# Transposition of the per-layer embedding input moved from the tensor engine and PSUM to blocked DMA loads and a vector-engine transpose

A Trainium2 kernel in raw Bass, reviewed for correctness before it was run.

## The reference

~~~python
import math
import jax, jax.numpy as jnp
from jax import lax
import numpy as np
D_MODEL = 1024
BATCH = 1
SEQ = 2048
DEPTH = 1
PLE_DIM = 256
RWKV_HEADS = 8
RWKV_HEAD_DIM = 64
RWKV_WIDTH = RWKV_HEADS * RWKV_HEAD_DIM
DECAY_LORA = 64
AAA_LORA = 64
MV_LORA = 32
GATE_LORA = 128
LNX_EPS = 64e-5
SWA_Q_HEADS = 8
SWA_KV_HEADS = 2
SWA_HEAD_DIM = 64
SWA_GROUP = SWA_Q_HEADS // SWA_KV_HEADS
SWA_WIDTH = SWA_Q_HEADS * SWA_HEAD_DIM
SWA_KV_WIDTH = SWA_KV_HEADS * SWA_HEAD_DIM
WINDOW = 128
BLOCK = 128
ATTN_SCALE = 1.0 / math.sqrt(SWA_HEAD_DIM)
REL_BUCKETS = 32
REL_MAX_DIST = 128
MIX_WIDTH = RWKV_WIDTH + SWA_WIDTH
D_FF = 4 * D_MODEL
NORM_EPS = 1e-6
RWKV_COLS = 3 * RWKV_WIDTH + DECAY_LORA + AAA_LORA + GATE_LORA
SWA_COLS = SWA_WIDTH + 2 * SWA_KV_WIDTH
IN_COLS = RWKV_COLS + SWA_COLS
kernel_name = "hymba_rwkv7_swa_sink_hybrid"
def rms_norm(x, g):
    xf = x.astype(jnp.float32)
    y = xf * lax.rsqrt(jnp.mean(xf * xf, axis=-1, keepdims=True) + NORM_EPS)
    return (y * g.astype(jnp.float32)).astype(x.dtype)
def token_shift(z, mu):
    prev = jnp.concatenate([jnp.zeros_like(z[:, :1]), z[:, :-1]], axis=1)
    return z + (prev - z) * mu
def t5_causal_bucket(dist):
    max_exact = REL_BUCKETS // 2
    n = jnp.maximum(dist, 0)
    nf = jnp.maximum(n, 1).astype(jnp.float32)
    large = max_exact + (jnp.log(nf / max_exact) / math.log(REL_MAX_DIST / max_exact)
                         * (REL_BUCKETS - max_exact)).astype(jnp.int32)
    large = jnp.minimum(large, REL_BUCKETS - 1)
    return jnp.where(n < max_exact, n, large)
def rwkv7_scan(r, decay, k, v, kk, a):
    def step(state, inp):
        r_t, w_t, k_t, v_t, kk_t, a_t = inp
        sa = jnp.einsum('bhvk,bhk->bhv', state, -kk_t)
        state = (state * w_t[:, :, None, :]
                 + sa[..., None] * (kk_t * a_t)[:, :, None, :]
                 + v_t[..., None] * k_t[:, :, None, :])
        y = jnp.einsum('bhvk,bhk->bhv', state, r_t)
        return state, y
    B, S, H, N = r.shape
    xs = tuple(jnp.swapaxes(t, 0, 1) for t in (r, decay, k, v, kk, a))
    s0 = jnp.zeros((B, H, N, N), jnp.float32)
    _, y = lax.scan(step, s0, xs)
    return jnp.swapaxes(y, 0, 1)
def swa_sink_attention(q, k, v, sinks, rel_bias):
    B, S = q.shape[0], q.shape[1]
    nb = S // BLOCK
    f32 = jnp.float32
    qb = q.astype(f32).reshape(B, nb, BLOCK, SWA_KV_HEADS, SWA_GROUP, SWA_HEAD_DIM)
    kb = k.astype(f32).reshape(B, nb, BLOCK, SWA_KV_HEADS, SWA_HEAD_DIM)
    vb = v.astype(f32).reshape(B, nb, BLOCK, SWA_KV_HEADS, SWA_HEAD_DIM)
    def with_prev(t):
        prev = jnp.concatenate([jnp.zeros_like(t[:, :1]), t[:, :-1]], axis=1)
        return jnp.concatenate([prev, t], axis=2)
    kw, vw = with_prev(kb), with_prev(vb)
    qi = jnp.arange(BLOCK)[:, None] + BLOCK
    ki = jnp.arange(2 * BLOCK)[None, :]
    dist = qi - ki
    blk = jnp.arange(nb)[:, None, None]
    valid = (dist >= 0) & (dist < WINDOW) & (blk * BLOCK + ki[None] - BLOCK >= 0)
    bias = rel_bias.astype(f32)[t5_causal_bucket(dist)]
    bias = jnp.transpose(bias, (2, 0, 1)).reshape(SWA_KV_HEADS, SWA_GROUP, BLOCK, 2 * BLOCK)
    logits = jnp.einsum('bnqhgd,bnkhd->bnhgqk', qb, kw) * ATTN_SCALE + bias
    logits = jnp.where(valid[None, :, None, None], logits, -jnp.inf)
    sink = sinks.astype(f32).reshape(SWA_KV_HEADS, SWA_GROUP)[None, None, :, :, None, None]
    m = jnp.maximum(jnp.max(logits, axis=-1, keepdims=True), sink)
    e = jnp.exp(logits - m)
    probs = e / (jnp.sum(e, axis=-1, keepdims=True) + jnp.exp(sink - m))
    out = jnp.einsum('bnhgqk,bnkhd->bnqhgd', probs, vw)
    return out.reshape(B, S, SWA_WIDTH).astype(q.dtype)
def setup_inputs(seed: int = 0) -> dict:
    key = jax.random.key(seed)
    ks = iter(jax.random.split(key, 40))
    f32 = jnp.float32
    def nrm(shape, scale):
        return jax.random.normal(next(ks), shape, f32) * scale
    def gain(shape):
        return 1.0 + nrm(shape, 0.05)
    L, Lm1 = DEPTH, DEPTH - 1
    return {
        "x": nrm((BATCH, SEQ, D_MODEL), 1.0),
        "p": nrm((DEPTH, BATCH, SEQ, PLE_DIM), 1.0),
        "norm_mix_g": gain((L, D_MODEL)),
        "w_in": nrm((L, D_MODEL, IN_COLS), D_MODEL ** -0.5),
        "mu_shift": jax.random.uniform(next(ks), (L, RWKV_COLS), f32),
        "w0": jax.random.uniform(next(ks), (L, RWKV_WIDTH), f32, -5.0, 0.0),
        "w_up": nrm((L, DECAY_LORA, RWKV_WIDTH), 0.1),
        "a0": nrm((L, RWKV_WIDTH), 0.1),
        "a_up": nrm((L, AAA_LORA, RWKV_WIDTH), 0.5 * AAA_LORA ** -0.5),
        "g_up": nrm((L, GATE_LORA, RWKV_WIDTH), GATE_LORA ** -0.5),
        "vres_down": nrm((Lm1, D_MODEL, MV_LORA), D_MODEL ** -0.5),
        "mu_vres": jax.random.uniform(next(ks), (Lm1, MV_LORA), f32),
        "v0": 1.0 + nrm((Lm1, RWKV_WIDTH), 0.1),
        "vres_up": nrm((Lm1, MV_LORA, RWKV_WIDTH), 0.5 * MV_LORA ** -0.5),
        "k_k": 0.85 + nrm((L, RWKV_WIDTH), 0.05),
        "k_a": 1.0 + nrm((L, RWKV_WIDTH), 0.05),
        "r_k": nrm((L, RWKV_HEADS, RWKV_HEAD_DIM), 0.1),
        "lnx_g": gain((L, RWKV_WIDTH)),
        "lnx_b": nrm((L, RWKV_WIDTH), 0.01),
        "sinks": nrm((L, SWA_Q_HEADS), 1.0),
        "rel_bias": nrm((REL_BUCKETS, SWA_Q_HEADS), 0.5),
        "w_out": nrm((L, MIX_WIDTH, D_MODEL), MIX_WIDTH ** -0.5),
        "norm_mlp_g": gain((L, D_MODEL)),
        "w_ff_up": nrm((L, D_MODEL, D_FF), D_MODEL ** -0.5),
        "w_ff_down": nrm((L, D_FF, D_MODEL), D_FF ** -0.5),
        "ple_proj": nrm((L, PLE_DIM, D_MODEL), PLE_DIM ** -0.5),
        "ple_norm_g": gain((L, D_MODEL)),
        "ple_gate": nrm((L, D_MODEL, D_MODEL), D_MODEL ** -0.5),
        "final_norm_g": gain((D_MODEL,)),
    }
def reference(x, p, norm_mix_g, w_in, mu_shift, w0, w_up, a0, a_up, g_up,
              vres_down, mu_vres, v0, vres_up, k_k, k_a, r_k, lnx_g, lnx_b,
              sinks, rel_bias, w_out, norm_mlp_g, w_ff_up, w_ff_down,
              ple_proj, ple_norm_g, ple_gate, final_norm_g):
    f32 = jnp.float32
    B, S = x.shape[0], x.shape[1]
    H, N = RWKV_HEADS, RWKV_HEAD_DIM
    v_first = None
    for i in range(DEPTH):
        h = rms_norm(x, norm_mix_g[i])
        w_cols = w_in[i]
        if i > 0:
            w_cols = jnp.concatenate([w_cols, vres_down[i - 1]], axis=1)
        z = h @ w_cols
        zs = token_shift(z[..., :RWKV_COLS].astype(f32), mu_shift[i].astype(f32))
        o = np.cumsum([RWKV_WIDTH, RWKV_WIDTH, RWKV_WIDTH, DECAY_LORA, AAA_LORA])
        r, k, v = zs[..., :o[0]], zs[..., o[0]:o[1]], zs[..., o[1]:o[2]]
        xw, xa, xg = zs[..., o[2]:o[3]], zs[..., o[3]:o[4]], zs[..., o[4]:]
        w = -jax.nn.softplus(-(w0[i].astype(f32) + jnp.tanh(xw) @ w_up[i].astype(f32))) - 0.5
        decay = jnp.exp(-jnp.exp(w))
        if i == 0:
            v_first = v
        else:
            zv = token_shift(z[..., IN_COLS:].astype(f32), mu_vres[i - 1].astype(f32))
            v = v + (v_first - v) * jax.nn.sigmoid(v0[i - 1].astype(f32) + zv @ vres_up[i - 1].astype(f32))
        a = jax.nn.sigmoid(a0[i].astype(f32) + xa @ a_up[i].astype(f32))
        g = jax.nn.sigmoid(xg) @ g_up[i].astype(f32)
        kk = (k * k_k[i].astype(f32)).reshape(B, S, H, N)
        kk = kk / jnp.maximum(jnp.linalg.norm(kk, axis=-1, keepdims=True), 1e-12)
        k = k * (1.0 + (a - 1.0) * k_a[i].astype(f32))
        rh, kh, vh = r.reshape(B, S, H, N), k.reshape(B, S, H, N), v.reshape(B, S, H, N)
        y = rwkv7_scan(rh, decay.reshape(B, S, H, N), kh, vh, kk, a.reshape(B, S, H, N))
        ym = jnp.mean(y, axis=-1, keepdims=True)
        yv = jnp.mean(jnp.square(y - ym), axis=-1, keepdims=True)
        y = ((y - ym) * lax.rsqrt(yv + LNX_EPS)).reshape(B, S, RWKV_WIDTH)
        y = (y * lnx_g[i].astype(f32) + lnx_b[i].astype(f32)).reshape(B, S, H, N)
        y = y + jnp.sum(rh * kh * r_k[i].astype(f32), axis=-1, keepdims=True) * vh
        rwkv_out = (y.reshape(B, S, RWKV_WIDTH) * g).astype(x.dtype)
        zq = z[..., RWKV_COLS:RWKV_COLS + SWA_WIDTH].reshape(B, S, SWA_Q_HEADS, SWA_HEAD_DIM)
        zk = z[..., RWKV_COLS + SWA_WIDTH:RWKV_COLS + SWA_WIDTH + SWA_KV_WIDTH].reshape(B, S, SWA_KV_HEADS, SWA_HEAD_DIM)
        zvv = z[..., RWKV_COLS + SWA_WIDTH + SWA_KV_WIDTH:IN_COLS].reshape(B, S, SWA_KV_HEADS, SWA_HEAD_DIM)
        swa_out = swa_sink_attention(zq, zk, zvv, sinks[i], rel_bias)
        x = x + jnp.concatenate([rwkv_out, swa_out], axis=-1) @ w_out[i]
        u = rms_norm(x, norm_mlp_g[i])
        x = x + jnp.square(jax.nn.relu(u @ w_ff_up[i])) @ w_ff_down[i]
        e = rms_norm(p[i] @ ple_proj[i], ple_norm_g[i])
        x = x + e * jax.nn.sigmoid(x @ ple_gate[i])
    return rms_norm(x, final_norm_g)
_drawn_inputs = setup_inputs
def setup_inputs(seed=0):
    import zlib
    import numpy as np
    out = dict(_drawn_inputs(seed))
    spreads = {}
    factors = {'w_up': 3.183,
     'a0': 3.799,
     'k_k': 14.715,
     'k_a': 2.73,
     'lnx_g': 3.455,
     'lnx_b': 30.276,
     'sinks': 8.0,
     'ple_norm_g': 3.36,
     'rel_bias': 3.228}
    for name, (base, spread) in spreads.items():
        noise = np.random.default_rng([zlib.crc32(name.encode()), seed]).standard_normal(out[name].shape)
        drawn = base * np.exp(spread * noise) if base else spread * noise
        out[name] = __import__('jax').numpy.asarray(drawn.astype(out[name].dtype))
    for name, factor in factors.items():
        out[name] = (out[name] * factor).astype(out[name].dtype)
    return out
~~~

## The kernel before

This version passed the check below.

Parts that the change does not touch are left out, as marked.

~~~python
from contextlib import ExitStack
import numpy as np
import concourse.bass as bass
from concourse import mybir
F32 = mybir.dt.float32
F32R = mybir.dt.float32r
ALU = mybir.AluOpType
ACT = mybir.ActivationFunctionType
AX = mybir.AxisListType
P = 128
SEQ, D, PLE, FF = 2048, 1024, 256, 4096
DK = D // P
TILES = SEQ // P
HEADS, HD = 8, 64
RW = HEADS * HD
PAIRS = RW // P
RWT = 14
ZT = 20
CH = 64
BUCKETS = 32
PADC = P
DECAY = float(np.exp(-0.5))
NEG = -1e30
NORM_EPS, LNX_EPS = 1e-6, 64e-5
EXT = 3 * P
HG, HGD = 4, FF // 4
TBK = 512
BLOCKS = SEQ // TBK
TPB = TBK // P
SUB = 32
LEVELS = 5
PV = {}
# ... lines 33 to 37 left out
NPV = _at
CC = {}
# ... lines 40 to 44 left out
NCC = _at
def shape_constants():
# ... lines 47 to 60 left out
    put("chunk_start", np.tile(np.arange(P) % CH != 0, (P, 1)))
# ... lines 62 to 93 left out
NORM_PE = upto("turn", 4)
NORM_DVE = [f"{s}{j}" for j in range(TPB) for s in ("inv", "xn")] + upto("lo", DK)
NORM_ACT = [f"{s}{j}" for j in range(TPB) for s in ("ss", "rms")] + upto("hi", DK)
PROJ_PE = upto("z", ZT)
PROJ_ACT = upto("copy", ZT)
PROJ_DVE = [f"{s}{f}" for f in range(RWT) for s in ("first", "diff", "zs", "keep")]
MIX_PE = (["lora", "gate", "norm", "spread", "bonus", "beta", "alpha", "kappa"] + upto("score", 4) + ["av", "keys", "att0", "mz0", "mz1",
           "mz2", "turn0", "mz3", "pv0", "att1", "mz4", "q", "b", "turn1", "pv1", "uw",
           "sa0", "grow0", "sa1", "grow1", "y_in", "y", "out"])
MIX_ACT = ["tanh", "sig_g", "kk_sq", "sw", "av", "nrm", "kk_wide", "p_inc", "p_inv", "p_exc", "gate", "beta_t", "avt", "vk",
# ... lines 104 to 107 left out
MIX_DVE = (["cum", "ascale", "kk_max", "kk_inv", "v_t", "kk", "alpha", "beta", "rk", "kappa", "ends", "rho", "yb", "alpha_t", "kappa_t"]
           + upto("mask", 4) + ["init", "up0", "m0"] + logits_of(0) + level_of(1) + level_of(2) + probs_of(0) + level_of(3)
           + level_of(4) + logits_of(1) + [f"z{LEVELS}", "inv_t", "inv", "q"] + probs_of(1)
           + ["b", "wT", "sa0", "grow0", "state0", "sa1", "grow1", "state1", "y_sum", "y_mean", "y", "y_var", "y_inv", "y_norm", "rw"])
MIX_POOL = ["kk_raw", "cumx", "kmod", "kka", "xt64", "y_sq", "rw_yb", "rw_gate"]
MIX_STEPS = 26
def per_group(step, tail):
    out = []
    for g in range(HG):
        out += step(g, "up") + (tail if g == HG - 1 else []) + step(g, "down")
    return out
FIN_PE = (each("out", 2, 4) + upto("turn", DK)
          + per_group(lambda g, s: [f"up{g}_{i}" for i in range(8)] if s == "up" else [f"down{g}_{n}_{j}" for n in range(2) for j in range(4)],
                      ["pt"])
          + each("ple", 2, 4) + upto("xt", DK) + each("gate", 2, 4))
FIN_PE.insert(FIN_PE.index("up0_0") + 1, "inv_row")
for _turned, _last in (("turn0", "out1_3"), ("xt0", "ple1_3")):
    FIN_PE.remove(_turned)
    FIN_PE.insert(FIN_PE.index(_last), _turned)
FIN_ACT = (upto("ss0_", 4) + upto("ss1_", 3) + upto("hi", 4) + ["ss1_3"] + [f"hi{k}" for k in range(4, DK)] + ["rms", "inv_row"]
           + per_group(lambda g, s: [f"{s}{g}_{i}" for i in range(8) for s in ("square", "exact")] if s == "up" else [], upto("p_hi", 2))
           + each("e_copy", 2, 4)[:-1] + ["x2_hi0", "e_copy1_3"] + [f"x2_hi{k}" for k in range(1, DK)] + [f"{s}{j}" for s in ("ess", "erms") for j in range(4)]
           + each("sig", 2, 4))
FIN_DVE = (each("out_add", 2, 4) + upto("lo", 4) + ["ss"] + [f"lo{k}" for k in range(4, DK)] + ["inv"]
           + per_group(lambda g, s: [f"{s}{g}_{i}" for i in range(8) for s in ("relu", "h_lo")] if s == "up"
                       else [f"down_add{g}_{n}_{j}" for n in range(2) for j in range(4)], upto("p_lo", 2))
           + upto("x2_lo", DK) + [f"{s}{j}" for j in range(4) for s in ("einv", "e_norm")]
           + [f"{s}{n}_{j}" for n in range(2) for j in range(4) for s in ("gmul", "x_add")])
END_ACT = upto("sum0_", 4) + ["sum1_0", "rms0"] + [f"{s}{j - (s == 'left')}" for j in range(1, 4) for s in ("sum1_", "rms", "left")] + ["left3"]
END_DVE = upto("gained", 4) + ["rest"] + [f"{s}{j}" for j in range(4) for s in ("inv", "right")]
LAST_ACT = upto("fss", 4) + upto("frms", 4)
LAST_DVE = [f"{s}{j}" for j in range(4) for s in ("finv", "fout")]
FIN_CHUNKS = 8 + HG * 16 + 2 + 8
BESIDE_PROJ = (5, 5, 7, 7, 7, 8, 9, 11, 13, 14, 16, 18, 19, 21, 24, 26, 27, 27, 28, 29, 30, 30, 30, 30, 32, 33, 34, 35, 36, 39, 40, 41,
               41, 43, 44, 45, 46, 48, 53, 55, 57, 59, 60, 62, 64, 65, 68, 69, 70, 70, 73, 73, 75, 76, 78, 79, 79, 81, 81, 82, 83, 84,
               85, 86, 86, 87, 88, 89, 89, 89, 89, 89, 89, 89, 89, 89, 91, 92, 93, 93, 95, 96, 97, 99, 99, 100, 101, 101, 103, 105,
               106, 107, 109, 111, 112, 113, 114, 115, 116, 116, 117, 118, 119, 119)
BESIDE_FIN = (1, 2, 3, 4, 4, 6, 6, 8, 12, 13, 14, 17, 19, 21, 24, 26, 27, 29, 30, 31, 32, 33, 33, 34, 36, 38, 38, 39, 41, 42, 42, 44,
# ... lines 146 to 172 left out
STAGES = {}
# ... lines 174 to 177 left out
def finish_layer(nc, x, p, mixT, out, params, consts, ple_g, final_g, w_out, w_up, w_down, w_ple, w_gate, first_block):
# ... lines 179 to 181 left out
    with ExitStack() as ctx:
        sb = lambda n, s, d=F32: ctx.enter_context(nc.sbuf_tensor(n, s, d))
        sem = lambda n: ctx.enter_context(nc.semaphore(n))
        ps = ctx.enter_context(nc.psum_tensor("ps", [P, 8, 512], F32))
        par, con = sb("par", [P, NPV]), sb("con", [P, NCC])
        raw = raw_f[:, :, :, :].rearrange("p s k f -> p (s k f)").rearrange("p (r c) -> p r c", r=4)
        w_hi, w_lo = sb("w_hi", [P, 2, 1024], F32R), sb("w_lo", [P, 2, 1024], F32R)
        act_hi, act_lo = sb("act_hi", [P, DK, TBK], F32R), sb("act_lo", [P, DK, TBK], F32R)
        h_hi, h_lo = sb("h_hi", [P, DK, TBK], F32R), sb("h_lo", [P, DK, TBK], F32R)
        e, xr = stage_f, sb("x", [P, TPB, D])
        inv_row = e[:, 0, 0:TBK]
        tmp = sb("tmp", [P, 2, 512])
        line = sb("line", [P, 2 * (TBK + 4)])
        zraw = line[:, :].rearrange("p (a t) -> p a t", a=2)
        pin, gain = line[:, 0:D].rearrange("p (j d) -> p j d", j=TPB), line[:, 0:D]
        edge = sb("edge", [P, RWT])
        stat = sb("stat", [P, 6, TPB])
        eps, lnx_eps = sb("eps", [P, 1]), sb("lnx_eps", [P, 1])
        ones = sb("ones", [P, P])
        bias, sink = sb("bias", [P, HEADS, 2 * P]), sb("sink", [P, HEADS])
        lora, gup = sb("lora", [P, RW]), sb("gup", [P, RW])
        ln = sb("ln", [P, 2, PAIRS])
        omka = sb("omka", [P, PAIRS])
        zs = sb("zs", [P, RWT, P])
        qT, kvT = sb("qT", [P, PAIRS, P]), sb("kvT", [P, 2, 2 * P])
        work = sb("work", [P, 7, RW])
        four = lambda i: work[:, i, :].rearrange("p (f t) -> p f t", f=PAIRS)
# ... lines 209 to 265 left out
        CONSTS = 7
        proj_chunk = lambda b, f: b * ZT + f
        fin_chunk = lambda b, i: BLOCKS * ZT + b * FIN_CHUNKS + i
        LAST_CHUNK = fin_chunk(BLOCKS - 1, FIN_CHUNKS - 1)
# ... lines 270 to 289 left out
        with nc.Block() as block:
            @block.sync
            def _(sp):
# ... lines 293 to 302 left out
                def load_x_tiles(b):
                    for j in range(TPB) if b else (0, 2):
                        if b:
                            sp.wait_ge(*norm_dve.done(b - 1, f"xn{j}"))
                        sp.dma_start(xr[:, j, :], x[b * TBK + j * P:b * TBK + (j + 1) * P, :]).then_inc(x_tile_in[j], 16)
                def stored_z(t):
                    for s in range(2):
                        sp.wait_ge(z_stored[s], 16 * (ZT // 2) * (t // TPB + 1))
                def load_qkv(t):
                    stored_z(t)
# ... lines 313 to 321 left out
                def load_v(t):
                    stored_z(t)
                    for i in range(P // SUB):
                        cols = slice(PADC + t * P + i * SUB, PADC + t * P + (i + 1) * SUB)
                        sp.dma_start(kappa_t[sub32(i), :].rearrange("d (b t) -> d b t", t=SUB),
                                     zT[8:12, :, cols].rearrange("f (b d) t -> d (f b) t", d=SUB)).then_inc(v_in, 16)
                def load_h(b):
                    sp.wait_ge(rw_stored, 16 * TPB * (b + 1))
                    sp.wait_ge(att_stored, 16 * TPB * (b + 1))
                    sp.wait_ge(*(fin_pe.done(b - 1, f"down{HG - 1}_1_3") if b else proj_pe.done(2, f"z{ZT - 1}")))
                    sp.dma_start(h_lo[:, :, :].bitcast(F32), mixT[:, :, b * TBK:(b + 1) * TBK].rearrange("k p t -> p k t")).then_inc(h_in, 16)
                def norm(b):
                    load_x_tiles(b)
# ... lines 335 to 339 left out
                def proj(b):
                    for f in range(ZT):
# ... lines 342 to 345 left out
                        sp.wait_ge(*(proj_dve.done(b, f"zs{f}") if f < RWT else proj_act.done(b, f"copy{f}")))
                        sp.dma_start(zT[f, :, PADC + b * TBK:PADC + (b + 1) * TBK], tmp[:, f % 2, :]).then_inc(z_stored[f % 2], 16)
                        if b == BLOCKS - 1 and f == 15:
                            load_h(0)
# ... lines 350 to 376 left out
                def fin(b):
# ... lines 378 to 382 left out
                    for i in range(8):
                        chunk()
                        yield
                        if i == 0:
                            if b:
                                sp.wait_ge(*fin_dve.done(b - 1, "x_add1_3"))
                            else:
                                sp.wait_ge(*norm_dve.done(BLOCKS - 1, "xn3"))
                            sp.dma_start(xr[:, :, :], x[b * TBK:(b + 1) * TBK, :].rearrange("(j p) d -> p j d", p=P)).then_inc(x_in, 16)
                        if i == 5:
                            if b:
                                store_out(b - 1)
                            else:
                                sp.wait_ge(*proj_dve.done(BLOCKS - 1, f"keep{RWT - 1}"))
                            sp.dma_start(pin, p[b * TBK:(b + 1) * TBK, :].rearrange("(j p) d -> p j d", p=P)).then_inc(p_in, 16)
                        yield
                    for r in range(4):
                        yield
                    for g in range(HG):
                        for i in range(8):
                            chunk()
                            yield
                            yield
                        if g == HG - 1:
                            yield
                        for i in range(8):
                            chunk()
                            yield
                            if g == HG - 1 and i == 0:
                                sp.wait_ge(*fin_pe.done(b, "pt"))
                                load_gain(ple_g)
                            yield
                    for i in range(2):
                        chunk()
                        yield
                        yield
                    for r in range(4):
                        yield
                    for i in range(8):
                        chunk()
                        yield
                        if i == 0 and b < BLOCKS - 1:
                            load_h(b + 1)
                        if i == 3:
                            sp.wait_ge(*fin_dve.done(b, "e_norm3"))
                            load_gain(final_g)
                        yield
                def load_gain(of):
                    sp.dma_start(gain, of.broadcast_to([P, D])).then_inc(gain_in, 16)
                def store_out(b):
                    for j in range(TPB):
                        if b < BLOCKS - 1:
                            sp.wait_ge(*last_dve.done(b, f"fout{j}"))
                        else:
                            sp.wait_ge(*end_act.done(0, f"left{j}"))
                            sp.wait_ge(*end_dve.done(0, f"right{j}"))
                        sp.dma_start(out[b * TBK + j * P:b * TBK + (j + 1) * P, :], e[:, j, :]).then_inc(out_stored, 16)
                whole_program(norm, proj, mix, fin)
                store_out(BLOCKS - 1)
                sp.wait_ge(out_stored, 16 * TPB * BLOCKS)
            @block.gpsimd
            def _(pool):
                G = nc.gpsimd
# ... lines 446 to 453 left out
                def mix(t):
                    r, k = zs[:, 0:4, :], zs[:, 4:8, :]
                    for step in range(MIX_STEPS):
# ... lines 457 to 461 left out
                        if step == 2:
                            pool.wait_ge(*mix_dve.done(t, "cum"))
                            G.tensor_tensor(four(SW), four(CUM), four(SW), ALU.subtract).then_inc(mix_pool.mark("cumx"), 1)
                            pool.wait_ge(*mix_dve.done(t, "ascale"))
                            G.tensor_tensor(four(KM), k, four(KM), ALU.mult).then_inc(mix_pool.mark("kmod"), 1)
# ... lines 467 to 509 left out
            def _(pe):
                T = nc.tensor
                used = 0
                def begin(n):
                    nonlocal used
                    assert used == n
                    used += 1
                    pe.wait_ge(w_lo_done, n + 1)
                    return n % 2
                def norm_round(b, r):
                    if r == 0:
                        for j in range(TPB):
                            pe.wait_ge(*norm_dve.done(b, f"xn{j}"))
                    else:
                        pe.wait_ge(*norm_dve.done(b, f"lo{2 * r - 1}"))
                    for k in (2 * r, 2 * r + 1):
                        for j in range(TPB):
# ... lines 527 to 764 left out
                def fin(b):
                    done = lambda marks, step: pe.wait_ge(*marks.done(b, step))
                    at = 0
                    def chunk():
# ... lines 769 to 771 left out
                    def by_tokens(s, hi, lo, k0, j, first, final, name, opens):
# ... lines 773 to 780 left out
                        if final:
                            mm.then_inc(fin_pe.mark(name), 1)
                    def turn(name, low, k):
                        if k >= 4:
                            done(fin_dve, f"{low}{(0, 1, 2, 4)[k - 4]}")
                        for j in range(4):
                            mm = T.transpose(ps[:, turn_bank(k), j * P:(j + 1) * P], xr[:, j, k * P:(k + 1) * P], ident)
                        mm.then_inc(fin_pe.mark(f"{name}{k}"), 1)
                    for n in range(2):
                        for c in range(4):
                            s = chunk()
                            if n == 0:
                                pe.wait_ge(*h_dve.done(b, f"lo{c}"))
                            for j in range(4):
                                if c == 0:
                                    if n:
                                        done(fin_dve, f"out_add0_{j}")
                                    elif b:
                                        pe.wait_ge(*fin_act.done(b - 1, f"sig1_{j}"))
                                    else:
                                        pe.wait_ge(*(proj_act.done(BLOCKS - 1, f"copy{ZT - 2 + j}") if j < 2 else
                                                     norm_dve.done(BLOCKS - 1, f"lo{DK - 1}")))
                                if n == 1 and c == 3 and j == 3:
# ... lines 804 to 808 left out
                    def up_half(s, g, i, half):
# ... lines 810 to 819 left out
                        if half:
                            mm.then_inc(fin_pe.mark(f"up{g}_{i}"), 1)
                    for r in range(4):
                        if r < 2:
# ... lines 824 to 835 left out
                    for g in range(HG):
                        for i in range(8):
# ... lines 838 to 843 left out
                                done(fin_dve, f"relu{g}_{i - 4}")
                            if g or i:
                                up_half(s, g, i, 0)
                            yield
                            up_half(s, g, i, 1)
                            if g == 0 and i == 0:
                                done(fin_dve, "inv")
                                for j in range(4):
                                    mm = T.transpose(ps[:, 2, j * P:(j + 1) * P], stat[:, 1, j:j + 1].broadcast_to([P, P]), ident)
                                mm.then_inc(fin_pe.mark("inv_row"), 1)
                            yield
                        if g == HG - 1:
                            pe.wait_ge(p_in, 16 * (b + 1))
                            done(fin_dve, f"relu{g}_4")
                            done(fin_dve, f"relu{g}_5")
                            for k in range(2):
                                for j in range(4):
                                    mm = T.transpose(ps[:, k, j * P:(j + 1) * P], pin[:, j, k * P:(k + 1) * P], ident)
                            mm.then_inc(fin_pe.mark("pt"), 1)
                            yield
                        for n in range(2):
                            for c in range(4):
                                s = chunk()
                                if n == 0:
                                    done(fin_dve, f"h_lo{g}_{2 * c + 1}")
                                for j in range(4):
                                    if c == 0:
                                        if n:
                                            done(fin_dve, f"down_add{g}_0_{j}")
                                        elif g == HG - 1 and j < 2:
                                            done(fin_dve, f"p_lo{j}")
                                        else:
                                            done(fin_dve, f"relu{g}_{last_up(g, j)}")
                                    by_tokens(s, h_hi, h_lo, 2 * c, j, c == 0, c == 3, f"down{g}_{n}_{j}", j == 0)
                                    if j % 2:
                                        yield
                    for n in range(2):
                        s = chunk()
                        if n == 0:
                            done(fin_dve, "p_lo1")
                        for j in range(4):
                            done(*((fin_act, f"e_copy0_{j}") if n else (fin_dve, f"down_add{HG - 1}_1_{j}")))
                            if n and j == 3:
                                done(fin_act, "e_copy1_0")
                                turn("xt", "x2_lo", 0)
                            by_tokens(s, act_hi, act_lo, 6, j, True, True, f"ple{n}_{j}", j == 0)
                            if j % 2:
                                yield
                    for r in range(4):
                        if r < 2:
                            for k in (2 * r, 2 * r + 1) if r else (1,):
                                done(fin_act, f"e_copy1_{k}")
# ... lines 896 to 919 left out
            def _(act):
                S = nc.scalar
                def high(n, freed=None):
# ... lines 923 to 927 left out
                    elif n >= 2:
                        act.wait_ge(w_used, n)
                    S.activation(w_hi[:, n % 2, :], raw[:, n % 4, :], ACT.Copy).then_inc(w_hi_done, 1)
                def norm_sums(b, j):
                    act.wait_ge(x_tile_in[j], 16 * (b + 1))
# ... lines 933 to 938 left out
                def norm_high(b, r):
                    act.wait_ge(*norm_pe.done(b, f"turn{r}"))
                    for k in (2 * r, 2 * r + 1):
                        S.activation(hT[b % 2][0][:, k, :], ps[:, norm_bank(b, k), :], ACT.Copy, scale=gain_of[0][:, k:k + 1]).then_inc(
                            norm_act.mark(f"hi{k}"), 1)
                def split_mix(b, c):
                    if c == 0:
                        act.wait_ge(h_in, 16 * (b + 1))
                    S.activation(h_hi[:, 2 * c:2 * c + 2, :], h_lo[:, 2 * c:2 * c + 2, :].bitcast(F32), ACT.Copy).then_inc(h_act.mark(f"hi{c}"), 1)
                def norm(b):
                    act.wait_ge(set_up, 2)
# ... lines 950 to 957 left out
                def bias_rows(f):
                    if f == 1:
                        act.wait_ge(ext_ps, 1)
                        S.activation(ext, ps[0:HEADS, M0, 0:EXT], ACT.Copy).then_inc(ext_sb, 1)
                        act.wait_ge(ext_sb, 1)
                        act.dma_start(bass.AP(skew, 0, [[P * EXT, HEADS], [1, EXT]]), ext).then_inc(row_st, 16)
# ... lines 964 to 999 left out
                def mix(t):
# ... lines 1001 to 1013 left out
                    for step in range(MIX_STEPS):
# ... lines 1015 to 1028 left out
                        if step == 2:
                            after(mix_dve, "kk_inv")
                            S.activation(alpha_t[:, :].rearrange("p (h d) -> p h d", h=HEADS), over(knorm[:, :], HD), ACT.Copy).then_inc(
                                mix_act.mark("kk_wide"), 1)
                            after(mix_dve, "cum")
# ... lines 1034 to 1045 left out
                        if step == 8:
# ... lines 1047 to 1049 left out
                            else:
                                after(mix_pe, "keys")
                                S.activation(vk[:, 1, :], pv_ps[:, 0:P], ACT.Copy)
                                S.activation(vk[:, 0, :], pv_ps[:, P:2 * P], ACT.Copy).then_inc(mix_act.mark("vk"), 1)
                        if step in (9, 13):
                            exps(step // 13)
# ... lines 1056 to 1064 left out
                def fin(b):
# ... lines 1066 to 1071 left out
                    def sums(n, j):
                        done(fin_dve, f"out_add{n}_{j}")
                        if n or j:
                            done(fin_act, f"ss{(4 * n + j - 1) // 4}_{(j - 1) % 4}")
                        S.activation(tmp[:, 0, :], xr[:, j, n * 512:(n + 1) * 512], ACT.Square, accum_out=stat[:, 4 + n, j:j + 1]).then_inc(
                            fin_act.mark(f"ss{n}_{j}"), 1)
                    for i in range(8):
# ... lines 1079 to 1092 left out
                    for r in range(4):
# ... lines 1094 to 1097 left out
                        for k in (2 * r, 2 * r + 1):
                            done(fin_pe, f"turn{k}")
                            S.activation(act_hi[:, k, :], ps[:, turn_bank(k), :], ACT.Copy, scale=gain_of[1][:, k:k + 1]).then_inc(fin_act.mark(f"hi{k}"), 1)
                        yield
                    done(fin_dve, "ss")
                    S.activation(stat[:, 5, :], stat[:, 4, :], ACT.Sqrt, scale=1.0 / D, bias=eps[:, 0:1]).then_inc(fin_act.mark("rms"), 1)
                    for g in range(HG):
                        for i in range(8):
                            if g or i:
                                chunk()
                            yield
                            if g == 0 and i == 0:
                                done(fin_pe, "inv_row")
                                if b:
                                    act.wait_ge(out_stored, 16 * TPB * b)
                                S.activation(inv_row, ps[:, 2, :], ACT.Copy).then_inc(fin_act.mark("inv_row"), 1)
                            done(fin_dve, f"relu{g}_{i}")
                            S.activation(h_hi[:, i, :], tmp[:, i % 2, :], ACT.Square).then_inc(fin_act.mark(f"square{g}_{i}"), 1)
                            S.activation(tmp[:, i % 2, :], tmp[:, i % 2, :], ACT.Square).then_inc(fin_act.mark(f"exact{g}_{i}"), 1)
                            yield
                        if g == HG - 1:
                            done(fin_pe, "pt")
                            for k in range(2):
                                S.activation(act_hi[:, 6 + k, :], ps[:, k, :], ACT.Copy).then_inc(fin_act.mark(f"p_hi{k}"), 1)
                            yield
                        for i in range(8):
                            chunk()
                            yield
                            yield
                    def x2_high(k):
                        done(fin_pe, f"xt{k}")
                        S.activation(act_hi[:, k, :], ps[:, turn_bank(k), :], ACT.Copy).then_inc(fin_act.mark(f"x2_hi{k}"), 1)
                    for n in range(2):
                        chunk()
                        yield
                        for j in range(4):
                            if n and j == 3:
                                x2_high(0)
                            done(fin_pe, f"ple{n}_{j}")
                            S.activation(e[:, j, n * 512:(n + 1) * 512], ps[:, j, :], ACT.Copy).then_inc(fin_act.mark(f"e_copy{n}_{j}"), 1)
                        yield
                    for r in range(4):
# ... lines 1140 to 1144 left out
                    for i in range(8):
# ... lines 1146 to 1162 left out
                        if i % 4 == 3:
                            n = i // 4
                            for j in range(4):
                                done(fin_pe, f"gate{n}_{j}")
                                if n or j >= 2:
                                    done(fin_dve, f"gmul{n if j >= 2 else n - 1}_{(j + 2) % 4}")
                                S.activation(tmp[:, j % 2, :], ps[:, j, :], ACT.Sigmoid).then_inc(fin_act.mark(f"sig{n}_{j}"), 1)
                        yield
                junk = tmp[:, :, :].rearrange("p a t -> p (a t)")
# ... lines 1172 to 1175 left out
                def end_left(j):
                    act.wait_ge(*end_dve.done(0, f"inv{j}"))
                    act.wait_ge(*end_dve.done(0, f"gained{j}"))
                    S.activation(e[:, j, 0:512], xr[:, j, 0:512], ACT.Copy, scale=stat[:, 3, j:j + 1]).then_inc(end_act.mark(f"left{j}"), 1)
                def last_sum(b, j, to):
                    act.wait_ge(*fin_dve.done(b, f"x_add1_{j}"))
# ... lines 1182 to 1217 left out
            def _(dve):
                V = nc.vector
                def low(n):
                    if n > LAST_CHUNK:
                        return
                    dve.wait_ge(w_hi_done, n + 1)
                    V.tensor_tensor(w_lo[:, n % 2, :], raw[:, n % 4, :], w_hi[:, n % 2, :].bitcast(F32), ALU.subtract).then_inc(w_lo_done, 1)
                def norm_scale(b, j):
                    dve.wait_ge(*norm_act.done(b, f"rms{j}"))
# ... lines 1227 to 1279 left out
                def mix(t):
# ... lines 1281 to 1330 left out
                    for step in range(MIX_STEPS):
# ... lines 1332 to 1446 left out
                        if step == 21:
# ... lines 1448 to 1452 left out
                            V.tensor_tensor(y.rearrange("p (f a v) -> p f a v", a=2, v=HD), y_ps,
                                            ysum[:, :].rearrange("p (f a) -> p f a", a=2).unsqueeze(3).broadcast_to([P, PAIRS, 2, HD]),
                                            ALU.subtract).then_inc(mix_dve.mark("y"), 1)
                        if step == 22:
                            after(mix_pool, "y_sq")
# ... lines 1458 to 1470 left out
                def fin(b):
# ... lines 1472 to 1492 left out
                    for r in range(4):
# ... lines 1494 to 1496 left out
                        for k in (2 * r, 2 * r + 1):
                            done(fin_act, f"hi{k}")
                            V.scalar_tensor_tensor(act_lo[:, k, :], ps[:, turn_bank(k), :], gain_of[1][:, k:k + 1], act_hi[:, k, :].bitcast(F32),
                                                   ALU.mult, ALU.subtract).then_inc(fin_dve.mark(f"lo{k}"), 1)
                        yield
                    done(fin_act, "rms")
                    V.reciprocal(stat[:, 1, :], stat[:, 5, :]).then_inc(fin_dve.mark("inv"), 1)
                    for g in range(HG):
                        for i in range(8):
                            chunk()
                            yield
                            if g == 0 and i == 0:
                                done(fin_act, "inv_row")
                            done(fin_pe, f"up{g}_{i}")
                            V.scalar_tensor_tensor(tmp[:, i % 2, :], ps[:, up_bank(g, i), :], 0.0, inv_row, ALU.max, ALU.mult).then_inc(
                                fin_dve.mark(f"relu{g}_{i}"), 1)
                            done(fin_act, f"exact{g}_{i}")
                            V.tensor_tensor(h_lo[:, i, :], tmp[:, i % 2, :], h_hi[:, i, :].bitcast(F32), ALU.subtract).then_inc(
                                fin_dve.mark(f"h_lo{g}_{i}"), 1)
                            yield
                        if g == HG - 1:
                            for k in range(2):
                                done(fin_act, f"p_hi{k}")
                                V.tensor_tensor(act_lo[:, 6 + k, :], ps[:, k, :], act_hi[:, 6 + k, :].bitcast(F32), ALU.subtract).then_inc(
                                    fin_dve.mark(f"p_lo{k}"), 1)
                            yield
                        for n in range(2):
                            for c in range(4):
                                chunk()
                                yield
                                if c == 3:
                                    for j in range(4):
                                        done(fin_pe, f"down{g}_{n}_{j}")
                                        V.tensor_tensor(xr[:, j, half(n)], ps[:, j, :], xr[:, j, half(n)], ALU.add).then_inc(
                                            fin_dve.mark(f"down_add{g}_{n}_{j}"), 1)
                                yield
                    for n in range(2):
                        chunk()
                        yield
                        yield
                    for r in range(4):
                        for k in (2 * r, 2 * r + 1):
                            done(fin_act, f"x2_hi{k}")
                            V.tensor_tensor(act_lo[:, k, :], ps[:, turn_bank(k), :], act_hi[:, k, :].bitcast(F32), ALU.subtract).then_inc(
                                fin_dve.mark(f"x2_lo{k}"), 1)
                        yield
                    for i in range(8):
                        chunk()
                        yield
                        if i == 1:
                            dve.wait_ge(gain_in, 16 * (2 * b + 1))
                            for j in range(4):
                                done(fin_act, f"erms{j}")
                                V.reciprocal(stat[:, 2, j:j + 1], stat[:, 2, j:j + 1]).then_inc(fin_dve.mark(f"einv{j}"), 1)
                                done(fin_dve, f"einv{j}")
                                V.scalar_tensor_tensor(e[:, j, :], e[:, j, :], stat[:, 2, j:j + 1], gain, ALU.mult, ALU.mult).then_inc(
                                    fin_dve.mark(f"e_norm{j}"), 1)
                        if b < BLOCKS - 1 and i in (4, 5):
                            split_mix(b + 1, 2 * (i - 4))
                            split_mix(b + 1, 2 * (i - 4) + 1)
                        if b == BLOCKS - 1 and i == 5:
                            dve.wait_ge(gain_in, 16 * (2 * b + 2))
                            for j in range(4):
                                done(fin_dve, f"x_add0_{j}")
                                V.tensor_tensor(xr[:, j, 0:512], e[:, j, 0:512], gain[:, 0:512], ALU.mult).then_inc(end_dve.mark(f"gained{j}"), 1)
                        if b == BLOCKS - 1 and i == 6:
                            dve.wait_ge(*end_act.done(0, "sum0_3"))
                            V.tensor_scalar(stat[:, 5, :], stat[:, 3, :], 1.0 / D, NORM_EPS, ALU.mult, ALU.add).then_inc(end_dve.mark("rest"), 1)
                        if i % 4 == 3:
                            n = i // 4
                            for j in range(4):
                                done(fin_act, f"sig{n}_{j}")
                                done(fin_dve, f"e_norm{j}")
                                V.tensor_tensor(e[:, j, half(n)], tmp[:, j % 2, :], e[:, j, half(n)], ALU.mult).then_inc(fin_dve.mark(f"gmul{n}_{j}"), 1)
                                done(fin_dve, f"gmul{n}_{j}")
                                V.tensor_tensor(e[:, j, half(n)], e[:, j, half(n)], xr[:, j, half(n)], ALU.add).then_inc(fin_dve.mark(f"x_add{n}_{j}"), 1)
                        yield
                def last_scale(b, j):
# ... lines 1575 to 1577 left out
                    dve.wait_ge(*last_dve.done(b, f"finv{j}"))
                    V.scalar_tensor_tensor(e[:, j, :], e[:, j, :], stat[:, 3, j:j + 1], gain, ALU.mult, ALU.mult).then_inc(
                        last_dve.mark(f"fout{j}"), 1)
                V.memset(att_mem[BUCKETS:BUCKETS + 1, 2 * EXT:2 * EXT + HEADS], 1.0).then_inc(relb_one, 1)
# ... lines 1582 to 1587 left out
                for j in range(TPB):
                    dve.wait_ge(*end_act.done(0, f"rms{j}"))
                    V.reciprocal(stat[:, 3, j:j + 1], stat[:, 3, j:j + 1]).then_inc(end_dve.mark(f"inv{j}"), 1)
                    dve.wait_ge(*end_dve.done(0, f"inv{j}"))
                    V.scalar_tensor_tensor(e[:, j, 512:], e[:, j, 512:], stat[:, 3, j:j + 1], gain[:, 512:], ALU.mult, ALU.mult).then_inc(
                        end_dve.mark(f"right{j}"), 1)
def pack(inputs):
# ... lines 1595 to 1619 left out
def build(nc, t, out):
    zT = nc.dram_tensor("zT", [ZT, P, PADC + SEQ], F32, kind="Internal")
    mixT = nc.dram_tensor("mixT", [2 * PAIRS, P, SEQ], F32, kind="Internal")
    skew = nc.dram_tensor("skew", [HEADS * P * EXT + P], F32, kind="Internal")
    norm_and_project(nc, t["x"], t["w_in"], t["params"], t["consts"], zT, t["onehot"], t["rel_bias"], skew)
    with ExitStack() as ctx:
        first_block = (ctx.enter_context(nc.sbuf_tensor("wraw_f", [P, 2, 4, 512], F32)),
                       ctx.enter_context(nc.sbuf_tensor("stage_f", [P, 4, D], F32)),
                       [ctx.enter_context(nc.semaphore(f"raw_in{s}_f")) for s in range(2)],
                       ctx.enter_context(nc.semaphore("first_mix_in_f")))
# ... lines 1630 to 1633 left out
def kernel(**inputs):
# ... lines 1635 to 1638 left out
    t = {k[3:]: nc.dram_tensor(k, v.shape, mybir.dt.from_np(v.dtype), kind="ExternalInput").ap() for k, v in arrays.items()}
    out = nc.dram_tensor("out_y", (SEQ, D), F32, kind="ExternalOutput").ap()
# ... lines 1641 to 1644 left out
~~~

## The change

The change takes the eight fp32 transposes of `p` off the tensor engine in the last feed-forward group of `fin`. Eight DMAs per token block place `p` in `pin` so that one 32x32-block vector transpose yields features on partitions and tokens along the free dimension in `tmp`. The scalar engine then rounds both halves into `act_hi[:, 6:8, :]` in one instruction, and the vector engine writes the remainder to `act_lo[:, 6:8, :]`. This frees PSUM banks 0 and 1 between the last up and down projections and lets the down matmuls start without waiting for `p`.

~~~diff
--- before.py
+++ after.py
@@ -117,21 +117,21 @@
         out += step(g, "up") + (tail if g == HG - 1 else []) + step(g, "down")
     return out
 FIN_PE = (each("out", 2, 4) + upto("turn", DK)
           + per_group(lambda g, s: [f"up{g}_{i}" for i in range(8)] if s == "up" else [f"down{g}_{n}_{j}" for n in range(2) for j in range(4)],
-                      ["pt"])
+                      [])
           + each("ple", 2, 4) + upto("xt", DK) + each("gate", 2, 4))
 FIN_PE.insert(FIN_PE.index("up0_0") + 1, "inv_row")
 for _turned, _last in (("turn0", "out1_3"), ("xt0", "ple1_3")):
     FIN_PE.remove(_turned)
     FIN_PE.insert(FIN_PE.index(_last), _turned)
 FIN_ACT = (upto("ss0_", 4) + upto("ss1_", 3) + upto("hi", 4) + ["ss1_3"] + [f"hi{k}" for k in range(4, DK)] + ["rms", "inv_row"]
-           + per_group(lambda g, s: [f"{s}{g}_{i}" for i in range(8) for s in ("square", "exact")] if s == "up" else [], upto("p_hi", 2))
+           + per_group(lambda g, s: [f"{s}{g}_{i}" for i in range(8) for s in ("square", "exact")] if s == "up" else [], ["p_hi"])
            + each("e_copy", 2, 4)[:-1] + ["x2_hi0", "e_copy1_3"] + [f"x2_hi{k}" for k in range(1, DK)] + [f"{s}{j}" for s in ("ess", "erms") for j in range(4)]
            + each("sig", 2, 4))
 FIN_DVE = (each("out_add", 2, 4) + upto("lo", 4) + ["ss"] + [f"lo{k}" for k in range(4, DK)] + ["inv"]
            + per_group(lambda g, s: [f"{s}{g}_{i}" for i in range(8) for s in ("relu", "h_lo")] if s == "up"
-                       else [f"down_add{g}_{n}_{j}" for n in range(2) for j in range(4)], upto("p_lo", 2))
+                       else [f"down_add{g}_{n}_{j}" for n in range(2) for j in range(4)], ["p_turn", "p_lo"])
            + upto("x2_lo", DK) + [f"{s}{j}" for j in range(4) for s in ("einv", "e_norm")]
            + [f"{s}{n}_{j}" for n in range(2) for j in range(4) for s in ("gmul", "x_add")])
 END_ACT = upto("sum0_", 4) + ["sum1_0", "rms0"] + [f"{s}{j - (s == 'left')}" for j in range(1, 4) for s in ("sum1_", "rms", "left")] + ["left3"]
 END_DVE = upto("gained", 4) + ["rest"] + [f"{s}{j}" for j in range(4) for s in ("inv", "right")]
@@ -192,9 +192,9 @@
         inv_row = e[:, 0, 0:TBK]
         tmp = sb("tmp", [P, 2, 512])
         line = sb("line", [P, 2 * (TBK + 4)])
         zraw = line[:, :].rearrange("p (a t) -> p a t", a=2)
-        pin, gain = line[:, 0:D].rearrange("p (j d) -> p j d", j=TPB), line[:, 0:D]
+        pin, gain = line[:, 0:D].rearrange("p (k t) -> p k t", k=2), line[:, 0:D]
         edge = sb("edge", [P, RWT])
         stat = sb("stat", [P, 6, TPB])
         eps, lnx_eps = sb("eps", [P, 1]), sb("lnx_eps", [P, 1])
         ones = sb("ones", [P, P])
@@ -393,9 +393,9 @@
                             if b:
                                 store_out(b - 1)
                             else:
                                 sp.wait_ge(*proj_dve.done(BLOCKS - 1, f"keep{RWT - 1}"))
-                            sp.dma_start(pin, p[b * TBK:(b + 1) * TBK, :].rearrange("(j p) d -> p j d", p=P)).then_inc(p_in, 16)
+                            load_p(b)
                         yield
                     for r in range(4):
                         yield
                     for g in range(HG):
@@ -408,9 +408,9 @@
                         for i in range(8):
                             chunk()
                             yield
                             if g == HG - 1 and i == 0:
-                                sp.wait_ge(*fin_pe.done(b, "pt"))
+                                sp.wait_ge(*fin_dve.done(b, "p_turn"))
                                 load_gain(ple_g)
                             yield
                     for i in range(2):
                         chunk()
@@ -426,8 +426,14 @@
                         if i == 3:
                             sp.wait_ge(*fin_dve.done(b, "e_norm3"))
                             load_gain(final_g)
                         yield
+                def load_p(b):
+                    for i in range(P // SUB):
+                        for k in range(2):
+                            cols = slice(k * P + i * SUB, k * P + (i + 1) * SUB)
+                            sp.dma_start(pin[sub32(i), k, :].rearrange("t (b d) -> t b d", d=SUB),
+                                         p[b * TBK:(b + 1) * TBK, cols].rearrange("(b t) d -> t b d", t=SUB)).then_inc(p_in, 16)
                 def load_gain(of):
                     sp.dma_start(gain, of.broadcast_to([P, D])).then_inc(gain_in, 16)
                 def store_out(b):
                     for j in range(TPB):
@@ -852,15 +858,8 @@
                                     mm = T.transpose(ps[:, 2, j * P:(j + 1) * P], stat[:, 1, j:j + 1].broadcast_to([P, P]), ident)
                                 mm.then_inc(fin_pe.mark("inv_row"), 1)
                             yield
                         if g == HG - 1:
-                            pe.wait_ge(p_in, 16 * (b + 1))
-                            done(fin_dve, f"relu{g}_4")
-                            done(fin_dve, f"relu{g}_5")
-                            for k in range(2):
-                                for j in range(4):
-                                    mm = T.transpose(ps[:, k, j * P:(j + 1) * P], pin[:, j, k * P:(k + 1) * P], ident)
-                            mm.then_inc(fin_pe.mark("pt"), 1)
                             yield
                         for n in range(2):
                             for c in range(4):
                                 s = chunk()
@@ -869,19 +868,17 @@
                                 for j in range(4):
                                     if c == 0:
                                         if n:
                                             done(fin_dve, f"down_add{g}_0_{j}")
-                                        elif g == HG - 1 and j < 2:
-                                            done(fin_dve, f"p_lo{j}")
                                         else:
                                             done(fin_dve, f"relu{g}_{last_up(g, j)}")
                                     by_tokens(s, h_hi, h_lo, 2 * c, j, c == 0, c == 3, f"down{g}_{n}_{j}", j == 0)
                                     if j % 2:
                                         yield
                     for n in range(2):
                         s = chunk()
                         if n == 0:
-                            done(fin_dve, "p_lo1")
+                            done(fin_dve, "p_lo")
                         for j in range(4):
                             done(*((fin_act, f"e_copy0_{j}") if n else (fin_dve, f"down_add{HG - 1}_1_{j}")))
                             if n and j == 3:
                                 done(fin_act, "e_copy1_0")
@@ -1115,15 +1112,16 @@
                             S.activation(h_hi[:, i, :], tmp[:, i % 2, :], ACT.Square).then_inc(fin_act.mark(f"square{g}_{i}"), 1)
                             S.activation(tmp[:, i % 2, :], tmp[:, i % 2, :], ACT.Square).then_inc(fin_act.mark(f"exact{g}_{i}"), 1)
                             yield
                         if g == HG - 1:
-                            done(fin_pe, "pt")
-                            for k in range(2):
-                                S.activation(act_hi[:, 6 + k, :], ps[:, k, :], ACT.Copy).then_inc(fin_act.mark(f"p_hi{k}"), 1)
                             yield
                         for i in range(8):
                             chunk()
                             yield
+                            if g == HG - 1 and i == 0:
+                                done(fin_pe, f"up{g}_7")
+                                done(fin_dve, "p_turn")
+                                S.activation(act_hi[:, 6:8, :], tmp[:, :, :], ACT.Copy).then_inc(fin_act.mark("p_hi"), 1)
                             yield
                     def x2_high(k):
                         done(fin_pe, f"xt{k}")
                         S.activation(act_hi[:, k, :], ps[:, turn_bank(k), :], ACT.Copy).then_inc(fin_act.mark(f"x2_hi{k}"), 1)
@@ -1514,17 +1512,21 @@
                             V.tensor_tensor(h_lo[:, i, :], tmp[:, i % 2, :], h_hi[:, i, :].bitcast(F32), ALU.subtract).then_inc(
                                 fin_dve.mark(f"h_lo{g}_{i}"), 1)
                             yield
                         if g == HG - 1:
-                            for k in range(2):
-                                done(fin_act, f"p_hi{k}")
-                                V.tensor_tensor(act_lo[:, 6 + k, :], ps[:, k, :], act_hi[:, 6 + k, :].bitcast(F32), ALU.subtract).then_inc(
-                                    fin_dve.mark(f"p_lo{k}"), 1)
+                            dve.wait_ge(p_in, 16 * 2 * (P // SUB) * (b + 1))
+                            done(fin_dve, f"h_lo{g}_7")
+                            V.transpose(tmp[:, :, :].rearrange("p k t -> p (k t)"), pin.rearrange("p k t -> p (k t)")).then_inc(
+                                fin_dve.mark("p_turn"), 1)
                             yield
                         for n in range(2):
                             for c in range(4):
                                 chunk()
                                 yield
+                                if g == HG - 1 and n == 0 and c == 1:
+                                    done(fin_act, "p_hi")
+                                    V.tensor_tensor(act_lo[:, 6:8, :], tmp[:, :, :], act_hi[:, 6:8, :].bitcast(F32), ALU.subtract).then_inc(
+                                        fin_dve.mark("p_lo"), 1)
                                 if c == 3:
                                     for j in range(4):
                                         done(fin_pe, f"down{g}_{n}_{j}")
                                         V.tensor_tensor(xr[:, j, half(n)], ps[:, j, :], xr[:, j, half(n)], ALU.add).then_inc(
~~~

## The check

The check is the build for the chip, then a run in the instruction-level simulator with its race detector on. The run must end, and the outputs must be finite and agree with the reference within bounds. The ways it can end:

A. it passes
B. a data race: two accesses to the same memory (SBUF, PSUM or DRAM) that nothing orders, a PSUM bank conflict among them
C. a semaphore race: a wait that different increments can meet, or an increment or clear that is not ordered with a wait and can change what the wait sees
D. deadlock or hang: instructions wait on each other for ever, whether the build finds the cycle, the simulator stops, or the run times out
E. NaN or inf turns up in an output or on the way
F. wrong values: finite, but they differ from the reference by more than the check allows
G. a read of memory that was never written or still holds another tile's data, or an access out of bounds
H. the build refuses the kernel: no space, an operand or instruction that the hardware rules do not allow, or a check of the builder such as low-precision accumulation
I. the chip stops the program with an error

## The review, before the run

**Layout.** `load_p` writes `pin[32i+t, k, 32b+d] = p[base+32b+t, 128k+32i+d]`, with 16 blocks of 32 along the free dimension. An in-place 32x32 block transpose gives `tmp[32i+d, k, 32b+t]`. That is feature `128k+32i+d` at token `32b+t`, the `[feature, token]` layout the PE transposes used to leave in banks 0 and 1. The four `i` and two `k` cover all 128 partitions and 1024 columns, so nothing unwritten is read. `load_v` already uses the same DMA form, 128-byte runs into `sub32(i)`. The VectorE page of the Trainium skill says that this transpose works on independent 32x32 blocks, which is what the arithmetic needs.

**`p_in`.** Each block adds 8 DMAs x 16 = 128. The wait is `16 * 2 * (P // SUB) * (b + 1)` = 128(b+1), so only the full count meets it. The sync engine waits on `p_turn` of block b before `load_gain(ple_g)`, long before `load_p(b + 1)`. Later increments therefore cannot meet an earlier wait.

**`line` (`pin` and `gain`).** `load_p` keeps its old guards: `store_out(b - 1)`, which waits for every `fout`, or `keep{RWT - 1}` for b = 0. The reader is now DVE, and `load_gain(ple_g)` now waits for `fin_dve.done(b, "p_turn")`. No PE read of `pin` remains.

**`tmp`.** Before the transpose, ACT's last accesses are `square3_7` and `exact3_7`. DVE waited for `exact3_7` before `h_lo3_7`, and then `done(fin_dve, f"h_lo{g}_7")` covers its own reads.
- `p_hi` reads `tmp` after `p_turn`.
- `p_lo` waits for `p_hi`, which itself waited for `p_turn`, so the read after write on the same engine is closed by a semaphore chain.
- Later ACT writes to `tmp` (the sigmoids, and any scratch use after the e copies) follow `e_copy`, which follows `ple`, which waits for `p_lo`.
- Mix steps already run beside the up phase, where `tmp` is live, so they should not own it. Their bodies are mostly not shown.

**`act_hi` and `act_lo`, slots 6 and 7.** The up matmuls read these slots until `up3_7`. `p_hi` now waits for `done(fin_pe, f"up{g}_7")` explicitly. `p_lo` inherits that through `p_hi`, and DVE also waited for `up3_7` before `relu3_7`. PE reads them in `ple` only after `done(fin_dve, "p_lo")`. The x2 copies that reuse slots 6 and 7 wait for `xt6` and `xt7`, issued after `ple`.

**PSUM banks 0 and 1.** `down3_0_0` and `down3_0_1` used to wait on `p_lo0` and `p_lo1`. They now take the general branch, `relu{g}_{last_up(g, j)}`. The removed code waited on `relu3_4` and `relu3_5` for those banks, which agrees with a modulo-four bank order in group 3. `last_up` already served the other groups and banks 2 and 3 of this one. Its definition is not shown.

**Lists and trips.** DVE emits `h_lo3_7`, `p_turn`, `p_lo`, `down_add3_0_0`, as the tail `["p_turn", "p_lo"]` demands. ACT emits `exact3_7`, `p_hi`, `e_copy0_0`. PE has an empty tail and no `pt`. All four engines shown keep the extra yield for `g == HG - 1`, so the interleaving with mix stays aligned.

**Deadlock.** Call the tail slot T. `p_turn` is in T, `p_hi` in T+2 and `p_lo` in T+4, and `ple` comes more than a dozen slots later. Every new cross-engine wait points backwards in this order. `p_turn` waits on a DMA issued in the out-projection phase.

**Numerics and rules.** The transpose moves fp32 bits, and the hi/lo split is unchanged. ACT still writes the F32R tile before the bitcast read. All new compute operands are in SBUF on 128 partitions, and no allocation is added. The three-dimensional ACT copy has the shape of `split_mix`.

The least trusted place is the hidden text: a leftover reference to `pt`, `p_hi0` or `p_lo1`, or a limit of the transpose builder at 1024 columns. Nothing shown points to either.

Chances: A 89%, B 3%, C 1%, D 2%, E 0.5%, F 1.5%, G 0.5%, H 2%, I 0.5%.

Forecast: A

## The result

The version passed the check. It also gave the right result on a Trainium2 chip.

## An earlier try

An earlier version of this change failed with a data race:

~~~text
RaceCondition: Single-core race (core 0)
WRITE(tmp) without proper synchronization with prior op READ(tmp) which is DVE instruction #1196, but this WRITE is only synchronized with DVE instructions through #1195.
Prior Instruction I-26645 : DVE TensorTensor wait:S[fin_act]>=82 out=[dt.float32r@h_lo_set+3584:[[4096, 128], [1, 512]]] in=[dt.float32@tmp_set+512:[[1024, 128], [1, 512]], dt.float32@h_hi_set+3584:[[4096, 128], [1, 512]]] op=AluOpType.subtract  update:S[fin_dve]++1
Current Instruction I-26648 : DVE StreamTranspose wait:S[fin_act]>=82 out=[dt.float32@tmp_set:[[1024, 128], [1, 1024]]] in=[dt.float32@line_set:[[1032, 128], [1, 1024]]]  update:S[fin_dve]++1
~~~

From that version to this one:

~~~diff
--- before.py
+++ after.py
@@ -1508,19 +1508,19 @@
                             done(fin_pe, f"up{g}_{i}")
                             V.scalar_tensor_tensor(tmp[:, i % 2, :], ps[:, up_bank(g, i), :], 0.0, inv_row, ALU.max, ALU.mult).then_inc(
                                 fin_dve.mark(f"relu{g}_{i}"), 1)
                             done(fin_act, f"exact{g}_{i}")
                             V.tensor_tensor(h_lo[:, i, :], tmp[:, i % 2, :], h_hi[:, i, :].bitcast(F32), ALU.subtract).then_inc(
                                 fin_dve.mark(f"h_lo{g}_{i}"), 1)
                             yield
                         if g == HG - 1:
                             dve.wait_ge(p_in, 16 * 2 * (P // SUB) * (b + 1))
-                            done(fin_act, f"exact{g}_7")
+                            done(fin_dve, f"h_lo{g}_7")
                             V.transpose(tmp[:, :, :].rearrange("p k t -> p (k t)"), pin.rearrange("p k t -> p (k t)")).then_inc(
                                 fin_dve.mark("p_turn"), 1)
                             yield
                         for n in range(2):
                             for c in range(4):
                                 chunk()
                                 yield
                                 if g == HG - 1 and n == 0 and c == 1:
                                     done(fin_act, "p_hi")
~~~

## Which parts matter

Each of these was run through the same check:

- the change without its part at lines 856 to 874 (from `pe.wait_ge(p_in, 16 * (b + 1))`) of the kernel before: was refused by the build ("IndexError: index 2 for dimension 1 is out of range [0, 2) for [128, 2, 512]. Note bass does not support negative indexing. /   line 924, in _: whole_program(norm, proj, mix, fin) /   line 170, in whole_program: side_by_side(fin(b - 1), [mix(t) for t in range(b * TPB, (b + 1) * TPB)], BESIDE_FIN)")
- the change without its part at lines 1126 to 1527 (from `yield`) of the kernel before: was refused by the build ("AssertionError: ('p_hi', 'e_copy0_0') /   line 170, in whole_program: side_by_side(fin(b - 1), [mix(t) for t in range(b * TPB, (b + 1) * TPB)], BESIDE_FIN) /   line 154, in side_by_side: next(fill)")

## Why

**`tmp`, the riskiest place.** The transpose overwrites both halves of `tmp`. Its last reader is on the same engine: the `h_lo3_7` subtract reads `tmp[:, 1, :]`. The line that orders the two is `done(fin_dve, f"h_lo{g}_7")`.

The earlier try had `done(fin_act, f"exact{g}_7")` there and failed with a data race. The report names a DVE TensorTensor that reads `tmp_set+512` and `h_hi_set+3584`. Since 3584 is 7 x 512, this is `h_lo` with i = 7. The other side is the StreamTranspose that writes `tmp_set` over 1024 columns.

Both instructions carry `S[fin_act]>=82`. Counting `FIN_ACT` gives 18 marks up to `inv_row` and 16 for each of four groups. Mark 82 is therefore `exact3_7` of the first block. The subtract already needed that mark, so waiting for it again said nothing about the subtract's own end. In `FIN_DVE`, `h_lo3_7` is mark 106 and `p_turn` is 107. The new wait names the reader itself.

The new wait loses nothing. `h_lo3_7` ran only after the count of 82, which includes the marks of both `square3_7` and `exact3_7`, so ACT is finished with `tmp` as well.

**The readers of the transpose.** ACT waits with `done(fin_dve, "p_turn")` before `p_hi`. DVE waits with `done(fin_act, "p_hi")` before `p_lo`, so its own read after write goes through a semaphore. What the check would say without either wait is not settled: the waits in `chunk`, partly hidden, may order some of these accesses too (not run).

**`act_hi` and `act_lo`, slots 6 and 7.** The up matmuls read them until `up3_7`. `p_hi` has `done(fin_pe, f"up{g}_7")`. The same order also follows through `relu3_7`, `exact3_7`, `h_lo3_7` and `p_turn`. Whether the explicit wait is needed is not settled (not run). In `ple`, PE reads the new contents after `done(fin_dve, "p_lo")`.

**`p_in`.** Eight DMAs add 16 each, 128 per block, and the wait asks for `16 * 2 * (P // SUB) * (b + 1)`. The old amount, `16 * (b + 1)`, could be met by parts of several DMAs (not run). The DMA page of the Trainium skill says that only the full count shows that the data has landed.

**`pin` and PE.** The new shape of `pin` and the removal of the PE transposes belong together. With the old PE part kept, the build stopped with "index 2 for dimension 1 is out of range [0, 2) for [128, 2, 512]". The old index `pin[:, j, ...]` runs j to 3.

**Mark lists.** With the part at lines 1126 to 1527 left out, the build stopped with "AssertionError: ('p_hi', 'e_copy0_0')". `FIN_ACT` promised `p_hi`, and the next mark met was `e_copy0_0`. This missing producer was thus caught at build time.

**Layout.** Block (i, b) of `pin` holds token `32b + t` on partition `32i + t` and feature `128k + 32i + d` along the free dimension. Transposing each block in its position gives feature by token. A swap of i and b in `load_p` would put blocks in the wrong place, and no semaphore would notice (not run). The match with the reference supports the map.

**PSUM.** Banks 0 and 1 no longer carry `p`, so `down3_0_0` and `down3_0_1` need only the `relu` waits for those banks. The body of `last_up` is not printed; the pass covers it.

## On a chip

This version also gave the right result on a Trainium2 chip. The earlier try has no chip result, so nothing shown says whether its write over a tile that an earlier DVE instruction reads would do harm there. The VectorE page of the Trainium skill measures same-engine read after write without a semaphore as unsafe, but gives no case of this write after read.

## The review in hindsight

The review forecast A and was right. The step that decided it is "then `done(fin_dve, f"h_lo{g}_7")` covers its own reads". It separated ACT's last accesses to `tmp` from DVE's own last read and asked for an ordering line for each. The earlier try failed exactly where that second line was absent.

The doubt about "a limit of the transpose builder at 1024 columns" is closed. The earlier try's report shows the StreamTranspose with 1024 columns on both sides, already built, and the final version passed. The pass speaks against the leftover names it feared; neither left-out run tested that case, since one stopped at an old index and the other at a missing mark.

Two small flaws remain. "An in-place 32x32 block transpose" is loose wording, since `pin` and `tmp` are different buffers and only the block positions are kept. The review also says that `p_hi` waits for `up3_7` "explicitly", but does not say that `p_turn` already implies it through `relu3_7`. The slot count T, T+2, T+4 agrees with the yields in the code.

## What to carry to other kernels

Off TensorE, when an instruction is moved to an engine that already uses its destination, find that engine's own last access to the buffer, besides those of the other engines, and check that a wait or an explicit drain covers its completion. A wait on the other engine for a step that came before that access says nothing about its end, as the earlier try showed. When one load becomes several on one semaphore, scale the wait to the full sum and check that no later load can add to it before the wait is met. When a tile's shape changes, find every old index into it.
